# A change to a kernel

A Trainium2 kernel in raw Bass. Each change is traced through the code before it is run; then its result is given, and at the end why.

## The inputs

From the reference program:

~~~python
D_MODEL = 1024
BATCH = 1
SEQ = 2048
DEPTH = 2
CHUNK = 64
D_MIX = D_MODEL
HEAD_DIM = 64
ATT_WIDTH = D_MIX // 2
ATT_HEADS = ATT_WIDTH // HEAD_DIM
ATT_KV_HEADS = ATT_HEADS // 4
ATT_GROUP = ATT_HEADS // ATT_KV_HEADS
KV_WIDTH = ATT_KV_HEADS * HEAD_DIM
WINDOW = 128
WINDOW_CHUNKS = WINDOW // CHUNK
POOL_WIDTH = D_MIX // 4
POOL_WINDOWS = (2, 4, 8, 16)
POOL_GROUPS = len(POOL_WINDOWS)
POOL_GROUP_DIM = POOL_WIDTH // POOL_GROUPS
RET_WIDTH = D_MIX // 4
RET_HEADS = RET_WIDTH // HEAD_DIM
ROPE_BASE = 10000.0
IN_SIZES = (ATT_WIDTH, KV_WIDTH, KV_WIDTH, POOL_WIDTH, RET_WIDTH, RET_WIDTH, RET_WIDTH, RET_WIDTH)
D_IN = sum(IN_SIZES)
IN_SPLITS = [int(s) for s in np.cumsum(IN_SIZES)[:-1]]
N_EXPERTS = 32
N_EXPERT_GROUPS = 8
EXPERTS_PER_GROUP = N_EXPERTS // N_EXPERT_GROUPS
TOP_K = 2
D_EXPERT = D_MODEL // 2
EPS = 1e-6
kernel_name = "hybrid_swa_pool_retention_grouped_moe"
_drawn_inputs = setup_inputs
def setup_inputs(seed: int = 0) -> dict:
    key = jax.random.key(seed)
    ks = jax.random.split(key, 16)
    f32 = jnp.float32
    n = lambda k, shape, sc: jax.random.normal(k, shape, f32) * sc
    return {
        "x": n(ks[0], (BATCH, SEQ, D_MODEL), 1.0),
        "norm_mix": 1.0 + n(ks[1], (DEPTH, D_MODEL), 0.1),
        "w_in": n(ks[2], (DEPTH, D_MODEL, D_IN), D_MODEL ** -0.5),
        "q_norm": 1.0 + n(ks[3], (DEPTH, HEAD_DIM), 0.1),
        "k_norm": 1.0 + n(ks[4], (DEPTH, HEAD_DIM), 0.1),
        "sinks": n(ks[5], (DEPTH, ATT_HEADS), 0.5),
        "pool_w": n(ks[6], (DEPTH, POOL_GROUPS, POOL_GROUP_DIM, POOL_GROUP_DIM), POOL_GROUP_DIM ** -0.5),
        "pool_scale": 1.0 + n(ks[7], (DEPTH, POOL_WIDTH), 0.1),
        "w_out": n(ks[8], (DEPTH, D_MIX, D_MODEL), 0.5 * D_MIX ** -0.5),
        "norm_ffn": 1.0 + n(ks[9], (DEPTH, D_MODEL), 0.1),
        "router_w": n(ks[10], (D_MODEL, N_EXPERTS), D_MODEL ** -0.5),
        "router_b": n(ks[11], (N_EXPERTS,), 0.01),
        "w_gate": n(ks[12], (DEPTH, N_EXPERTS, D_MODEL, D_EXPERT), D_MODEL ** -0.5),
        "w_up": n(ks[13], (DEPTH, N_EXPERTS, D_MODEL, D_EXPERT), D_MODEL ** -0.5),
        "w_down": n(ks[14], (DEPTH, N_EXPERTS, D_EXPERT, D_MODEL), 0.5 * D_EXPERT ** -0.5),
    }
def setup_inputs(seed=0):
    import zlib
    import numpy as np
    out = dict(_drawn_inputs(seed))
    spreads = {}
    factors = {'sinks': 6.636}
    for name, (base, spread) in spreads.items():
        noise = np.random.default_rng([zlib.crc32(name.encode()), seed]).standard_normal(out[name].shape)
        drawn = base * np.exp(spread * noise) if base else spread * noise
        out[name] = __import__('jax').numpy.asarray(drawn.astype(out[name].dtype))
    for name, factor in factors.items():
        out[name] = (out[name] * factor).astype(out[name].dtype)
    return out
~~~

## The kernel

This version passes the check below. Parts that the changes do not touch are left out, as marked.

~~~python
from contextlib import ExitStack
import numpy as np
import concourse.bass as bass
from concourse import mybir
P = 128
SEQ, D, DEPTH = 2048, 1024, 2
TILES = SEQ // P
DC = D // P
DIN = 2048
HD = 64
QW, KVW, UW, RW = 512, 128, 256, 256
Q0, K0, V0 = 0, QW, QW + KVW
# ... lines 13 to 15 left out
NE, DE = 32, 512
FC = DE // P
NT = 168
WIDTHS = (P,) + (NT,) * 3 + (155,) * 3 + (150,) * 3 + (145,) + (140,) * 3 + (135,) * 3 + (130,) + (P,) * 14
# ... lines 20 to 28 left out
ROUNDS = -(-SEQ // NT)
STRIDE = ROUNDS * NT
# ... lines 31 to 42 left out
X = mybir.AxisListType.X
# ... lines 44 to 52 left out
def constant_arrays():
# ... lines 54 to 73 left out
    put("thr", np.tile(np.arange(ROUNDS), (P, 1)))
# ... lines 75 to 77 left out
    put("per_width", np.tile(1.0 / np.array(WIDTHS), (P, 1)))
    put("offset", np.tile((1.015 + FIRST * (np.arange(32) == 0)) / np.array(WIDTHS), (P, 1)))
# ... lines 80 to 86 left out
    scale = np.concatenate([gamma[None] ** at, gamma[None] ** -at * HD ** -0.5], 1)
# ... lines 88 to 101 left out
    both = lambda a: np.concatenate([a, a], 1)[:, :, None]
# ... lines 103 to 114 left out
def program(nc, x, small, w_in, w_out, w_gate, w_up, w_down, consts_d, rot_d, pads_d, out):
# ... lines 116 to 119 left out
    with ExitStack() as ctx:
        def sb(name, cols, dt=F32):
            return ctx.enter_context(nc.sbuf_tensor(name, [P, cols], dt))
        def sem(name):
            return ctx.enter_context(nc.semaphore(name))
        bank = [ctx.enter_context(nc.psum_tensor(f"bank{i}", [P, 512], F32)) for i in range(8)]
        bA, bB, bC, bD, bE, bF, bIP0, bIP1 = bank
        bIP = [bIP0, bIP1]
        cst = sb("cst", NCONST)
        def const(name, p0=0, p1=P):
            at, n = CONSTS[name]
            return cst[p0:p1, at:at + n]
        ident, before, ones, causal = (const(n) for n in ("ident", "before", "ones", "causal"))
# ... lines 133 to 143 left out
        gffn8 = par[:, 572:580]
        qgs = sb("qgs", 1)
        base = sb("base", 32)
        rounds = sb("rounds", 1, I32)
# ... lines 148 to 151 left out
        order = sb("order", 32, I32)
        chosen = sb("chosen", 1, I32)
        keyed = sb("keyed", 32)
        stat = sb("stat", 64)
        rf = [stat[:, 62 + k:63 + k] for k in range(2)]
        newton = sb("newton", 48)
        tok = sb("tok", 2)
# ... lines 159 to 173 left out
        keys, hot_keys, ranks, count = sq[:, 0:32], sq[:, 32:96], sq[:, 96:98], sq[:, 98:102]
# ... lines 175 to 196 left out
        r32, oh1, oh2, pick, slots, junk = (part("mix", 32) for _ in range(6))
# ... lines 198 to 201 left out
        spots = [rt[0].rearrange("p n h d -> p (n h d)")[:, P * k:P * k + P] for k in range(2)]
        by_column = [proj[0][:, D * k:D * k + D] for k in range(2)]
        sloti = [sb(f"sloti{b}", 2, I32) for b in range(2)]
        pay = [sb(f"pay{b}", 4, I32) for b in range(2)]
# ... lines 206 to 209 left out
        piece = part("moe", NE * GMAX).bitcast(I32).rearrange("p (i g) -> p i g", i=NE)
# ... lines 211 to 216 left out
        xf_full, xq_full = sem("xf_full"), sem("xq_full")
        x_stored, h_stored, table_clear = sem("x_stored"), sem("h_stored"), sem("table_clear")
        w_full = [[sem(f"w_full{g}{b}") for b in range(2)] for g in range(3)]
# ... lines 220 to 225 stand in the diff
        sumsq_f, rf_ready, hT_ready = sem("sumsq_f"), sem("rf_ready"), sem("hT_ready")
        proj_psum, proj_ready = sem("proj_psum"), sem("proj_ready")
        qk_ready, rope_ready, pe_qkrT = sem("qk_ready"), sem("rope_ready"), sem("pe_qkrT")
# ... lines 229 to 243 left out
        slots_free = sem("slots_free")
        rounds_ready, keys_ready, pe_order = sem("rounds_ready"), sem("keys_ready"), sem("pe_order")
        gu_done, down_done = sem("gu_done"), sem("down_done")
        x_turned, xT_ready = sem("x_turned"), sem("xT_ready")
# ... lines 248 to 257 left out
        def xT_at(b, w):
            return xT_all[b].rearrange("p (n w) -> p n w", n=DC)[:, :, 0:w]
        def windows(tile, at, n, stride, w):
            g = -(-w // 32)
            step = w // g
            first = tile[:, at:at + 32]
# ... lines 264 to 268 left out
        def wait_alone(e, s, value):
            e.wait_ge(s, value)
            e.sem_inc(passed, 1)
# ... lines 272 to 283 left out
        def read_rounds(e, l):
            wait_alone(e, rounds_ready, l + 1)
# ... lines 286 to 289 left out
        def _(e):
# ... lines 291 to 293 left out
            with e.Fori(0, DEPTH) as l:
                h0 = e.snap(halves)
                def load_x(dst, full, t):
                    with e.If(l == 0):
                        e.dma_start(dst, x[rows(t), :]).then_inc(full, 16)
                    with e.Else():
                        e.dma_start(dst, out[rows(t), :]).then_inc(full, 16)
# ... lines 301 to 317 left out
                wait_alone(e, down_done, h0 * 2 + 1)
# ... lines 319 to 324 left out
                wait_alone(e, down_done, h0 * 2 + 2)
                with e.If(l > 0):
                    load_par()
                    wait_alone(e, x_adds, h0 * 2 + 1)
# ... lines 329 to 352 left out
                def step(s, b, front, back, tail):
                    t0 = l * TILES + s
                    if s == TILES:
# ... lines 356 to 358 left out
                        e.dma_start(tab[:, 0, 0, :], table[bass.ds(e.snap(chosen0 * STRIDE), P), :]).then_inc(early_in, 16)
# ... lines 360 to 362 left out
                    if tail:
                        wait_alone(e, h2n_ready, t0 - 1)
                        if s == TILES:
                            wait_alone(e, rows0_in, h0 + 16)
# ... lines 367 to 383 left out
                def load_weights(i, b, n=None):
                    for g in range(2):
                        for k, w in enumerate((w_gate, w_up)):
                            src = w[bass.ds(l, 1), bass.ds(i, 1), :, :].rearrange("o u (p d) f -> p (o u d) f", d=DC)
                            e.dma_start(wexp[:, b, g, k * 2048:(k + 1) * 2048].rearrange("p (d f) -> p d f", d=4),
                                        src[:, 4 * g:4 * g + 4, :]).then_inc(w_full[g][b], 16)
                    if n is not None:
                        wait_alone(e, down_done, n + 1)
                    for k in range(2):
                        src = w_down[bass.ds(l, 1), bass.ds(i, 1), k * 256:(k + 1) * 256, :]
                        e.dma_start(wexp[:, b, 2, k * 2048:(k + 1) * 2048].rearrange("p (f c) -> p f c", f=2),
                                    src.rearrange("o u (f p) c -> p (o u f) c", p=P)).then_inc(w_full[2][b], 16)
                steps(e, step)
                def load_table(i, slot, full):
                    w, g = WIDTHS[i], GROUPS[i]
                    for a in range(4):
                        e.dma_start(tab[32 * a:32 * a + w // g, i, 0:g, :], table[bass.ds(slot, w), :].rearrange(
                            "(g s) c -> s g c", g=g)).then_inc(full, 16)
                    if BY_ROWS[i]:
# ... lines 403 to 409 stand in the diff
                    h = e.snap(halves)
                    wait_alone(e, x_adds, h * 2 + 1)
                    def expert(i, half, b, w):
# ... lines 413 to 429 stand in the diff
                    e.reg_add(halves, halves, NE // 2)
            wait_alone(e, x_adds, e.snap(halves) * 2 + 1)
            e.wait_ge(x_stored, DEPTH * TILES * 16)
# ... lines 433 to 436 left out
        def _(e):
# ... lines 438 to 458 left out
            with e.Fori(0, DEPTH) as l:
                def step(s, b, front, back, tail):
# ... lines 461 to 467 left out
                    if front:
# ... lines 469 to 471 left out
                        dst = rk.rearrange("p (h k d) -> p h k d", h=8, k=2)
# ... lines 473 to 513 left out
                        e.tensor_tensor(dT[b], dT[b], uT[:, :, 16:], ALU.subtract).then_inc(pool_ready, 1)
# ... lines 515 to 522 left out
                    if tail:
                        wait_alone(e, slots_ready, t0 - 1)
                        for k in range(2):
                            e.indirect_dma_start(
                                table, bass.IndirectOffsetOnAxis(ap=sloti[b][:, k:k + 1].bitcast(U32), axis=0),
                                pay[b][:, 2 * k:2 * k + 2], None).then_inc(slots_written, 16)
                        wait_alone(e, slots_written, (t0 - 1) * 32)
                        e.nop().then_inc(slots_free, 1)
# ... lines 531 to 535 left out
                with e.Fori(0, R) as r:
# ... lines 537 to 546 left out
                    def gather(i, b, w):
# ... lines 548 to 552 left out
                        wait_alone(e, tab_full[i % 4], (turn * tables_to(NE - 4 + i % 4) + tables_to(i)) * 16)
# ... lines 554 to 595 left out
        def _(e):
# ... lines 597 to 602 left out
            with e.Fori(0, DEPTH) as l:
# ... lines 604 to 606 left out
                def sumsq_front(s, b):
                    e.wait_ge(xf_full, (l * TILES + s + 1) * 16)
                    a(squares, xf, ACT.Square, accum_out=stat[:, 0:1]).then_inc(sumsq_f, 1)
                def scale_win(n):
                    for d in range(DC):
# ... lines 612 to 615 left out
                        a(win[:, n, d], win[:, n, d], ACT.Copy, scale=gmix8[:, d:d + 1]).then_inc(win_scaled, 1)
# ... lines 617 to 624 left out
                def step(s, b, front, back, tail):
                    t0 = l * TILES + s
                    o = 1 - b
                    if back:
# ... lines 629 to 632 left out
                        a(kTr[:, :, :, o], bD[:, 0:256].rearrange("p (g c n) -> p g c n", g=2, c=2), ACT.Copy,
                          scale=kg).then_inc(qkT_ready, 1)
                        e.wait_ge(proj_ready, t0 * 4)
                        a(eg, proj[o][:, RG0:RG0 + RW], ACT.Exp, scale=-1.0).then_inc(exp_gate, 1)
                    if front:
# ... lines 638 to 642 left out
                        a(proj[b][:, 0:512], bIP0[:, :], ACT.Copy, scale=rf[b]).then_inc(proj_ready, 1)
# ... lines 644 to 647 left out
                    if back:
                        e.wait_ge(neg_max, t0)
                        for k in range(2):
                            for g in range(4):
                                n = 4 * k + g
                                a(pr[:, k, g], (bC, bD)[k][:, g * P:(g + 1) * P], ACT.Exp, bias=stat[:, 16 + n:17 + n],
                                  scale=1.0, accum_out=stat[:, 24 + n:25 + n])
                        a(stat[:, 40:48], stat[:, 32:40], ACT.Exp).then_inc(exp_done, 1)
                    if front:
# ... lines 657 to 660 left out
                        a(proj[b][:, 512:768], bIP1[:, 0:256], ACT.Copy, scale=rf[b]).then_inc(proj_ready, 1)
                        if isinstance(s, int) and s == 1:
                            folded(1)
                    def router():
                        e.wait_ge(pe_parts, t0 - 1)
                        a(logits4, bA[:, 0:P], ACT.Copy).then_inc(parts_read, 1)
                        e.wait_ge(r2_ready, t0 - 1)
                        e.wait_ge(pe_router, t0 - 1)
                        a(es, bA[:, 256:288], ACT.Exp, scale=stat[:, 1:2]).then_inc(exp_router, 1)
                    def sumsq_new(s, o):
                        e.wait_ge(x_new, (l * TILES + s) * 2)
                        a(squares, xr[o], ACT.Square, accum_out=stat[:, 4:5]).then_inc(sumsq_2, 1)
                    def h2T_in():
                        e.wait_ge(pe_h2T, l * 2 + s - TILES + 1)
                        a(h2T[:, 4:8], bB[:, :].rearrange("p (d n) -> p d n", d=4), ACT.Copy).then_inc(h2T_half, 1)
# ... lines 676 to 682 left out
                    if tail and not back:
                        own = xr[1 - TILES % 2]
                        a(by_column[1].rearrange("p (d a i) -> p a d i", a=4, d=DC), own.rearrange("p (a d i) -> p a d i", a=4, d=DC),
                          ACT.Copy, scale=stat[:, 5:6]).then_inc(columns_ready, 1)
                        a(hq, own, ACT.Copy, scale=stat[:, 5:6]).then_inc(h2n_ready, 1)
# ... lines 688 to 692 left out
                    if front:
# ... lines 694 to 696 left out
                        a(rfb, bA[:, 384:512], ACT.Copy).then_inc(rfb_ready, 1)
                        e.wait_ge(proj_psum, t0 * 4 + 3)
                        a(proj[b][:, 1024:1536], bIP0[:, :], ACT.Copy, scale=rf[b]).then_inc(proj_ready, 1)
# ... lines 700 to 707 left out
                    if front:
                        e.wait_ge(proj_psum, t0 * 4 + 4)
                        a(proj[b][:, 1536:2048], bIP1[:, :], ACT.Copy, scale=rf[b]).then_inc(proj_ready, 1)
                    if back:
                        e.wait_ge(pe_pv, t0)
                        a(mixT[:, 0:4].rearrange("p j n -> p (j n)"), bF[:, :], ACT.Copy).then_inc(attn_ready, 1)
                        if s == TILES:
                            router()
                            e.wait_ge(h2n_ready, t0 - 1)
                            a(by_column[0].rearrange("p (d a i) -> p a d i", a=4, d=DC), h2n.rearrange("p (a d i) -> p a d i", a=4, d=DC),
                              ACT.Copy).then_inc(columns_ready, 1)
                        if s != TILES - 1:
                            sumsq_new(s, o)
# ... lines 721 to 728 stand in the diff
                wait_alone(e, h_stored, (l + 1) * TILES * 16)
                wait_alone(e, x_stored, (l + 1) * TILES * 16)
                with e.Fori(0, R) as r:
                    h = e.snap(halves)
                    turn = e.snap(turns)
                    with e.If(r > 0):
                        rows0_in_columns(turn)
                    def y_scale(i, b):
                        if BY_ROWS[i]:
# ... lines 738 to 742 left out
                            for k in range(2):
                                if k == 0:
                                    e.wait_ge(down_half, turn * TURN_ROWS + sum(BY_ROWS[:i + 1]))
                                else:
                                    e.wait_ge(down_done, h * 2 + i + 3)
                                a(ysb[b][:, 512 * k:512 * k + 512], (bF, bIP0)[k][:, :], ACT.Copy,
                                  scale=weight.bitcast(F32)).then_inc(y_scaled, 1)
# ... lines 750 to 752 left out
                        for g in range(GROUPS[i]):
                            y = ysb[b][:, g * PIECE:(g + 1) * PIECE]
                            a(y, y, ACT.Copy, scale=tab[:, i, g, 1:2].bitcast(F32)).then_inc(y_scaled, 1)
                    def expert(i, half, b, w):
# ... lines 757 to 761 left out
                        a(sgm[:, 0:2], bC[:, 0:3 * w].rearrange("p (k n) -> p k n", n=w)[:, 0::2], ACT.Silu).then_inc(silu_done, 1)
# ... lines 763 to 766 left out
                    y_scale(NE - 1, 1)
                    e.reg_add(halves, halves, NE // 2)
                    e.reg_add(turns, turns, 1)
        @block.vector
        def _(e):
            v = nc.vector
            e.nop().then_inc(rank_read, 1)
            e.nop().then_inc(slots_free, 2)
            e.nop().then_inc(gu_done, 4)
            e.nop().then_inc(down_done, 2)
            e.nop().then_inc(y_turned, 1)
            halves = e.alloc_register("dve_halves")
            e.reg_mov(halves, 0)
            turns = e.alloc_register("dve_turns")
# ... lines 781 to 797 stand in the diff
            def bc(ap, shape):
                return ap.to_broadcast(shape)
            def norm_front(l, s, b):
                e.wait_ge(sumsq_f, l * TILES + s + 1)
                rstd(rf[b], stat[:, 0:1], D)
                v.tensor_scalar(diag[b], ident, rf[b], None, ALU.mult).then_inc(rf_ready, 1)
            e.wait_ge(consts_full, 16)
            with e.Fori(0, DEPTH) as l:
                e.wait_ge(par_full, (l + 1) * 16)
                v.tensor_tensor(rw, rw, bc(gffn8.unsqueeze(2), [P, DC, NE]), ALU.mult)
                v.tensor_tensor(pw, pw, bc(pscale.unsqueeze(2), [P, 2, P]), ALU.mult).then_inc(maps_ready, 1)
                v.tensor_scalar(qgs[:, :], qg, HD ** -0.5, None, ALU.mult)
                v.tensor_copy(base[:, :], const("slot0"))
# ... lines 811 to 816 left out
                e.wait_ge(x_adds, e.snap(halves) * 2 + 1)
                hT_of(0)
                norm_front(l, 0, 0)
                def norm_2(s, o):
# ... lines 821 to 823 left out
                    v.tensor_scalar(stat[:, 1:2], stat[:, 5:6], -1.0, None, ALU.mult).then_inc(r2_ready, 1)
# ... lines 825 to 830 left out
                    v.tensor_scalar(h2n, xr[o], stat[:, 5:6], None, ALU.mult).then_inc(h2n_ready, 1)
# ... lines 832 to 837 left out
                def step(s, b, front, back, tail):
# ... lines 839 to 883 left out
                    if back:
# ... lines 885 to 895 left out
                        v.tensor_tensor(pr.rearrange("p a g n -> p (a g) n"), pr.rearrange("p a g n -> p (a g) n"),
                                        bc(stat[:, 24:32].unsqueeze(2), [P, 8, P]), ALU.mult).then_inc(probs_ready, 1)
                    if front and has_next(s):
                        norm_front(l, s + 1, o)
                    if back:
                        e.wait_ge(pe_ykv, t0)
                        v.tensor_tensor(kv, bB[:, 0:128].rearrange("p (j e) -> p j e", j=2), state[o], ALU.add)
                        e.drain().then_inc(kvd_read, 1)
                        v.tensor_tensor(state[b], kv, bc(const("gamma").unsqueeze(2), [P, 2, HD]), ALU.mult)
                        e.wait_ge(ysq_ready, t0)
                        v.tensor_reduce(stat[:, 48:52], ysq.rearrange("p a j e -> p (a j) e"), X, ALU.add)
                        e.drain()
                        rstd(stat[:, 48:52], stat[:, 48:52], HD)
                        for k in range(2):
                            v.tensor_tensor(z[:, k], (bE, bF)[k][:, 256:384].rearrange("p (h e) -> p h e", h=2),
                                            bc(stat[:, 48 + 2 * k:50 + 2 * k].unsqueeze(2), [P, 2, HD]), ALU.mult)
                        e.drain().then_inc(z_ready, 1)
# ... lines 913 to 920 stand in the diff
                    if s == TILES:
                        pick_experts(l, s)
                    if front:
# ... lines 924 to 926 left out
                        v.tensor_reduce(stat[:, 52:62], sq.rearrange("p (h d) -> p h d", h=10), X, ALU.add)
                        e.drain()
                        rstd(stat[:, 52:62], stat[:, 52:62], HD)
                        v.tensor_tensor(qn.rearrange("p (h d) -> p h d", h=8), proj[b][:, 0:512].rearrange("p (h d) -> p h d", h=8),
                                        bc(stat[:, 52:60].unsqueeze(2), [P, 8, HD]), ALU.mult)
                        for k in range(2):
                            v.tensor_tensor(kn.rearrange("p (g k d) -> p g k d", g=2, k=2)[:, :, k],
                                            proj[b][:, 512:640].rearrange("p (h d) -> p h d", h=2),
                                            bc(stat[:, 60:62].unsqueeze(2), [P, 2, HD]), ALU.mult)
# ... lines 936 to 967 left out
                def pick_experts(l, s):
                    e.wait_ge(exp_router, l * TILES + s - 1)
                    v.tensor_scalar(es, es, 1.0, None, ALU.add)
                    e.drain()
                    v.reciprocal(sc, es)
                    e.drain()
                    v.tensor_tensor(bi, sc, rb, ALU.add)
                    e.drain()
                    of4 = bi.rearrange("p (g k) -> p g k", g=8)
                    other, own = bc(of4.unsqueeze(2), [P, 8, 4, 4]), bc(of4.unsqueeze(3), [P, 8, 4, 4])
                    b4 = bi.rearrange("p (g k j) -> p g k j", g=8, k=2)
                    v.tensor_tensor(g2, b4[:, :, :, 0], b4[:, :, :, 1], ALU.max)
                    v.tensor_tensor(g2n, b4[:, :, :, 0], b4[:, :, :, 1], ALU.min)
                    v.tensor_tensor(rivals[:, :, :, 4:8], other, own, ALU.is_equal)
                    e.drain()
                    v.tensor_tensor(g8[0], g2[:, :, 0], g2[:, :, 1], ALU.max)
                    v.tensor_tensor(g8[1], g2[:, :, 0], g2[:, :, 1], ALU.min)
                    v.tensor_tensor(g8[2], g2n[:, :, 0], g2n[:, :, 1], ALU.max)
                    v.tensor_tensor(rivals[:, :, :, 0:4], other, own, ALU.is_gt)
                    e.drain()
                    v.tensor_tensor(g8[1], g8[1], g8[2], ALU.max)
                    v.tensor_tensor(rivals[:, :, :, 4:8], rivals[:, :, :, 4:8],
                                    bc(const("ahead").rearrange("p (j k) -> p j k", j=4).unsqueeze(1), [P, 8, 4, 4]), ALU.mult)
                    e.drain()
                    v.tensor_tensor(g8[0], g8[0], g8[1], ALU.add)
                    v.tensor_reduce(losses, rivals.rearrange("p g j k -> p (g j) k"), X, ALU.add)
                    e.drain()
                    first_of(g8[0], 8, stat[:, 2:3], g8[3], const("rev8"))
                    hot = bc(g8[3].unsqueeze(2), [P, 8, 4])
                    by_group = lambda t: t.rearrange("p (g k) -> p g k", g=8)
                    v.scalar_tensor_tensor(out=by_group(pick), in0=by_group(losses), scalar=2.0, in1=hot,
                                           op0=ALU.is_lt, op1=ALU.mult).then_inc(picks_ready, 1)
                    for k, oh in enumerate((oh1, oh2)):
                        v.scalar_tensor_tensor(out=by_group(oh), in0=by_group(losses), scalar=float(k), in1=hot,
                                               op0=ALU.is_equal, op1=ALU.mult)
                    e.drain()
                def weigh_experts():
                    v.tensor_tensor_reduce(junk, oh1, sc, 1.0, 0.0, ALU.mult, ALU.add, stat[:, 6:7])
                    e.drain()
                    v.tensor_tensor_reduce(junk, oh2, sc, 1.0, 0.0, ALU.mult, ALU.add, stat[:, 7:8])
                    e.drain()
                    v.tensor_tensor(stat[:, 3:4], stat[:, 6:7], stat[:, 7:8], ALU.add)
                    e.drain()
                    v.reciprocal(stat[:, 3:4], stat[:, 3:4])
# ... lines 1012 to 1022 stand in the diff
                    if s == TILES + 1:
                        spot(1)
                    v.tensor_tensor(base[:, :], bank[:, 416:448], base[:, :], ALU.add)
                    v.tensor_tensor_reduce(junk, oh1, slots, 1.0, 0.0, ALU.mult, ALU.add, slotf[:, 0:1])
# ... lines 1027 to 1032 stand in the diff
                    v.tensor_tensor(first_pick, first_hot, pick, ALU.mult)
                    e.drain()
                    v.scalar_tensor_tensor(out=r32, in0=slots, scalar=1.0, in1=first_pick, op0=ALU.add, op1=ALU.mult)
                    e.drain()
                    v.tensor_reduce(first_at[:, 1:2], r32, X, ALU.add)
                    e.drain()
                    v.tensor_scalar(spots[k], bF[:, 0:P], first_at[:, 0:1], first_at[:, 1:2], ALU.add, ALU.is_equal).then_inc(spots_ready, 1)
                def choose():
                    v.tensor_tensor(junk, const("slot0"), base[:, :], ALU.subtract)
                    e.drain()
                    v.scalar_tensor_tensor(out=r32, in0=junk, scalar=32.0, in1=const("place32"), op0=ALU.mult, op1=ALU.add)
                    e.drain()
                    v.tensor_reduce(ranks[:, 0:1], r32, X, ALU.max)
                    e.drain()
                    v.scalar_tensor_tensor(out=junk, in0=r32, scalar=ranks[:, 0:1], in1=const("place32"),
                                           op0=ALU.is_equal, op1=ALU.mult)
                    v.scalar_tensor_tensor(out=keyed[:, :], in0=r32, scalar=ranks[:, 0:1], in1=const("first"),
                                           op0=ALU.is_equal, op1=ALU.mult)
# ... lines 1051 to 1060 left out
                v.tensor_tensor(base[:, :], base[:, :], const("slot0"), ALU.subtract)
# ... lines 1062 to 1064 left out
                v.tensor_tensor_reduce(junk, keys[:, :], ident[:, 0:32], 1.0, 0.0, ALU.mult, ALU.add, ranks[:, 0:1])
                e.drain()
                v.tensor_scalar(junk, keys[:, :], ranks[:, 0:1], None, ALU.is_gt)
                e.drain()
                v.tensor_reduce(ranks[:, 1:2], junk, X, ALU.add)
                e.drain()
                for k, what in enumerate((ranks[:, 0:1], const("token"))):
                    v.scalar_tensor_tensor(out=hot_keys[:, 32 * k:32 * k + 32], in0=const("place32"), scalar=ranks[:, 1:2],
                                           in1=bc(what, [P, 32]), op0=ALU.is_equal, op1=ALU.mult)
                e.drain().then_inc(keys_ready, 1)
# ... lines 1075 to 1099 stand in the diff
                    h = e.snap(halves)
                    turn = e.snap(turns)
                    def x_in(i, n, b, w):
                        xT = xT_at(b, w)
# ... lines 1104 to 1112 left out
                        v.tensor_tensor(xT, xT, bc(gffn8.unsqueeze(2), [P, DC, w]), ALU.mult).then_inc(xT_ready, 1)
                    def y_turn(i, n, b, w):
                        e.wait_ge(down_done, n + 3)
# ... lines 1116 to 1143 left out
        def _(e):
# ... lines 1145 to 1148 left out
            mm = nc.tensor.matmul
# ... lines 1150 to 1152 left out
            with e.Fori(0, DEPTH) as l:
                e.wait_ge(y_turned, e.snap(halves) * 2 + 1)
                e.wait_ge(par_full, (l + 1) * 16)
                def step(s, b, front, back, tail):
                    t0 = l * TILES + s
                    o = 1 - b
                    first = isinstance(s, int) and s == 1
                    def chunk(n, part=(0, DC)):
# ... lines 1161 to 1171 left out
                        if n == 1:
                            for d in range(DC):
                                if not (back or tail):
                                    e.wait_ge(win_scaled, l * DC * 4 + n * DC + d + 1)
                                mm(bIP1[:, 0:256], hT[:, d], win[:, 1, d, 0:256], start=(d == 0), stop=(d == DC - 1),
                                   skip_group_check=True)
# ... lines 1178 to 1189 left out
                    def rank(t0, bank=bE):
                        e.wait_ge(picks_ready, t0 - 1)
                        mm(bank[:, 384:416], before, pick, start=True, stop=True)
                        mm(bank[:, 416:448], ones, pick, start=True, stop=True).then_inc(pe_rank, 1)
                    def h2T_turn(o):
                        for d in range(DC):
                            dst = (bA, bB)[d // 4][:, (d % 4) * P:(d % 4) * P + P]
# ... lines 1197 to 1221 left out
                    def router_fold():
                        e.wait_ge(parts_read, t0 - 1)
                        mm(bA[:, 256:288], logits4, const("fold"), start=True, stop=True).then_inc(pe_router, 1)
# ... lines 1225 to 1258 left out
                    if back:
                        e.wait_ge(qkT_ready, t0)
                        for g in range(2):
                            for c in range(2):
                                for a in range(2):
# ... lines 1264 to 1266 left out
                                    dst = (bC, bD)[a]
# ... lines 1268 to 1288 left out
                    if tail and not back:
# ... lines 1290 to 1292 left out
                        mm(bF[:, 0:P], ones, causal, start=True, stop=True).then_inc(pe_numbers, 1)
# ... lines 1294 to 1301 left out
                    if front:
# ... lines 1303 to 1305 left out
                        mm(bA[:, 384:512], ones, diag[b], start=True, stop=True).then_inc(pe_rfb, 1)
# ... lines 1307 to 1335 left out
                    if back:
# ... lines 1337 to 1339 left out
                        for g in range(2):
                            for c in range(2):
                                for a in range(2):
                                    ph = slice(64 * a, 64 * a + 64)
                                    val = (v0w[o] if c == 0 else proj[o][:, V0:V0 + KVW])[:, 64 * g:64 * g + 64]
                                    dst = bF[ph, :].rearrange("p (j n) -> p j n", j=4)[:, 2 * g:2 * g + 2, 64 * c:64 * c + 64]
# ... lines 1346 to 1352 left out
                    if back and s < TILES - 1:
                        for k in range(2):
                            e.wait_ge(proj_ready, t0 * 4 + 3 + k)
                            project(t0, o, k, (0, DC))
                            if k == 0 and tail:
                                rank(t0)
                    elif s == TILES:
# ... lines 1360 to 1365 left out
                    elif tail:
                        if not back:
                            rows_turn(e.snap(turns))
                            add_spots(0)
                            e.wait_ge(rank_read, t0 - 1)
                            rank(t0)
                            add_spots(1).then_inc(pe_rows0, 1)
                def rows_turn(turn):
                    wait_alone(e, rows0_in, turn * 16 + 16)
                    for d in range(DC):
                        dst = (bC, bD)[d // 4][:, d % 4 * P:d % 4 * P + P]
                        for a in range(4):
                            at = a * PIECE + d * 32
                            j = mm(dst[32 * a:32 * a + 32], rows0[:, at:at + 32], ident, start=(d % 4 == 0), stop=True,
                                   skip_group_check=True)
                    return j
                def add_spots(k):
                    e.wait_ge(columns_ready, l * 2 + k + 1)
                    e.wait_ge(spots_ready, l * 2 + k + 1)
                    for d in range(DC):
                        j = mm((bC, bD)[d // 4][:, d % 4 * P:d % 4 * P + P], by_column[k][:, d * P:d * P + P], spots[k], start=False, stop=True, skip_group_check=True)
                    return j
                steps(e, step)
                e.wait_ge(keys_ready, l + 1)
                mm(bB[:, 0:64], ones, hot_keys[:, :], start=True, stop=True).then_inc(pe_order, 1)
                e.wait_ge(x_new, (l + 1) * TILES * 2)
                wait_alone(e, rank_read, (l + 1) * TILES + 1)
                def turn_of(h, turn):
                    def hidden(b, f, k, d, w):
                        xT = xT_at(b, w)
                        lhs = wexp[:, b, d // 4, k * 2048 + d % 4 * 512 + f * P:k * 2048 + d % 4 * 512 + f * P + P]
                        start = d == 0 and k == 0 and f != 1
                        return mm(gu_at(f, k, w), lhs, xT[:, d, 0:w], start=start, stop=(d == DC - 1), skip_group_check=True)
# ... lines 1399 to 1413 stand in the diff
                                    j = hidden(b, f, k, d, w)
                            if f >= 2:
                                j.then_inc(gu_done, 1)
                        e.wait_ge(y_turned, n + 1)
                        wait_alone(e, w_full[2][b], (h + half + 1) * 32)
                        if BY_ROWS[i]:
                            for f, k in ((0, 0), (1, 0), (0, 1), (1, 1), (2, 0), (3, 0), (2, 1), (3, 1)):
# ... lines 1421 to 1423 left out
                                j = mm((bF, bIP0)[k][:, :], hTm[:, f, 0:w], columns[:, 2 * k:2 * k + 2], start=(f == 0), stop=(f == FC - 1))
                                if f == FC - 1:
                                    j.then_inc(down_done if k else down_half, 1)
                            return
                        for f in range(FC):
                            if f != 2:
                                wait_alone(e, hid_ready, n * 3 + (1, 2, 2, 3)[f])
                            for d in range(DC):
                                lhs = wexp[:, b, 2, f * D + d * P:f * D + d * P + P]
                                dst = (bF, bIP0, bIP1)[d // 3][:, (d % 3) * w:(d % 3) * w + w]
                                j = mm(dst, lhs, hTm[:, f, 0:w], start=(f == 0 and d % 3 == 0), stop=(f == FC - 1), skip_group_check=True)
                        j.then_inc(down_done, 1)
# ... lines 1436 to 1457 left out
    arrays.update((name, by_quarters(inputs[name], 2)) for name in ("w_gate", "w_up"))
# ... lines 1459 to 1467 left out
~~~

## The check

Each version is built for the chip and then run in the instruction-level simulator with its race detector on. The run must end, and the outputs must be finite and agree with the reference within bounds. A version can fail by a data race, a semaphore race, a deadlock, NaN or inf, wrong values, a read of memory that it has not written, or a refusal by the build. The simulator fills memory that was never written with NaN and refuses most reads of bytes that still belong to an earlier tile.

## Change 1, to the kernel above

~~~diff
--- before.py
+++ after.py
@@ -220,6 +220,7 @@
         tab_full = [sem(f"tab_full{j}") for j in range(4)]
         slots_written, added = sem("slots_written"), sem("added")
         gathered = [sem(f"gathered{b}") for b in range(2)]
+        order_ready = sem("order_ready")
         early_in, spots_ready, pe_numbers, columns_ready = sem("early_in"), sem("spots_ready"), sem("pe_numbers"), sem("columns_ready")
         tab0_in, rows0_in, chosen_ready, down_half = sem("tab0_in"), sem("rows0_in"), sem("chosen_ready"), sem("down_half")
         pe_rows0, xT_part = sem("pe_rows0"), sem("xT_part")
@@ -403,7 +404,11 @@
                         e.dma_start(tab[:, i, GMAX - 1, :], table[bass.ds(slot, P), :]).then_inc(full, 16)
                 def load_table0(slot):
                     e.dma_start(tab0[:, :], table[bass.ds(slot, P), :]).then_inc(tab0_in, 16)
+                wait_alone(e, order_ready, l + 1)
+                second = e.value_load(order[0:1, 1:2], min_val=0, max_val=NE - 1)
                 wait_alone(e, slots_written, (l + 1) * TILES * 32)
+                load_table(1, e.snap(second * STRIDE), tab_full[1])
+                load_weights(second, 1, h0 * 2 + 1)
                 load_table0(e.snap(e.value_load(chosen[0:1, 0:1], min_val=0, max_val=NE - 1) * STRIDE))
                 R = read_rounds(e, l)
                 with e.Fori(0, R) as r:
@@ -413,17 +418,19 @@
                         n = h * 2 + i
                         wait_alone(e, gu_done, n * 2 + 2)
                         if i == 0:
-                            first = e.value_load(order[0:1, 0:1], min_val=0, max_val=NE - 1)
-                            slot = e.snap(first * STRIDE + r * w)
                             with e.If(r > 0):
-                                load_table0(slot)
+                                first = e.value_load(order[0:1, 0:1], min_val=0, max_val=NE - 1)
+                                load_table0(e.snap(first * STRIDE + r * w))
+                                following = e.value_load(order[0:1, 1:2], min_val=0, max_val=NE - 1)
+                                load_table(1, e.snap(following * STRIDE + r * WIDTHS[1]), tab_full[1])
+                                load_weights(first, b, n)
+                            return
                         if i < NE - 1:
                             following = e.value_load(order[0:1, i + 1:i + 2], min_val=0, max_val=NE - 1)
                             load_table(i + 1, e.snap(following * STRIDE + r * WIDTHS[i + 1]), tab_full[(i + 1) % 4])
-                        if i == 0:
+                        if i == 1:
                             with e.If(r > 0):
-                                wait_alone(e, down_done, n + 1)
-                                load_weights(first, b)
+                                load_weights(e.value_load(order[0:1, 1:2], min_val=0, max_val=NE - 1), b, n)
                         else:
                             load_weights(e.value_load(order[0:1, i:i + 1], min_val=0, max_val=NE - 1), b, n)
                     experts(expert)
@@ -721,8 +728,8 @@
                 steps(e, step)
                 def rows0_in_columns(turn):
                     e.wait_ge(pe_rows0, turn + 1)
-                    for d in range(4, DC):
-                        a(xT_at(0, P)[:, d], bD[:, (d - 4) * P:(d - 3) * P], ACT.Copy, scale=gffn8[:, d:d + 1])
+                    for d in range(4):
+                        a(xT_at(0, P)[:, d], bC[:, d * P:(d + 1) * P], ACT.Copy, scale=gffn8[:, d:d + 1])
                     e.drain().then_inc(xT_part, 1)
                 rows0_in_columns(e.snap(turns))
                 R = read_rounds(e, l)
@@ -781,17 +788,22 @@
             e.reg_mov(turns, 0)
             def rstd(dst, src, n):
                 w = dst.shape[1]
-                val, y, t = newton[:, 0:w], newton[:, 16:16 + w], newton[:, 32:32 + w]
+                val, y, t, half = newton[:, 0:w], newton[:, 16:16 + w], newton[:, 32:32 + w], newton[:, 15:16]
                 v.tensor_scalar(val, src, 1.0 / n, EPS, ALU.mult, ALU.add)
                 e.drain()
                 v.tensor_scalar(t.bitcast(I32), val.bitcast(I32), 1, None, ALU.logical_shift_right)
+                if w == 1:
+                    v.tensor_scalar(half, val, -0.5, None, ALU.mult)
                 e.drain()
                 v.tensor_scalar(y.bitcast(I32), t.bitcast(I32), -1.0, float(0x5f3759df), ALU.mult, ALU.add)
                 e.drain()
                 for k in range(3):
-                    v.tensor_tensor(t, y, y, ALU.mult)
-                    e.drain()
-                    v.scalar_tensor_tensor(out=t, in0=t, scalar=-0.5, in1=val, op0=ALU.mult, op1=ALU.mult)
+                    if w == 1:
+                        v.scalar_tensor_tensor(out=t, in0=y, scalar=y, in1=half, op0=ALU.mult, op1=ALU.mult)
+                    else:
+                        v.tensor_tensor(t, y, y, ALU.mult)
+                        e.drain()
+                        v.scalar_tensor_tensor(out=t, in0=t, scalar=-0.5, in1=val, op0=ALU.mult, op1=ALU.mult)
                     e.drain()
                     v.scalar_tensor_tensor(out=dst if k == 2 else y, in0=t, scalar=1.5, in1=y, op0=ALU.add, op1=ALU.mult)
                     e.drain()
@@ -913,8 +925,10 @@
                     if s == TILES:
                         h2T_in()
                         norm_2(TILES - 1, b)
-                    if tail and s != TILES:
+                    if tail and s < TILES:
                         route(l, s, b)
+                    elif s > TILES:
+                        pick_experts(l, s)
                     if back:
                         e.wait_ge(pe_ycT, t0)
                         v.tensor_copy(mixT[:, 6:8].rearrange("p j n -> p (j n)"), bE[:, 0:256]).then_inc(ycT_ready, 1)
@@ -1012,11 +1026,14 @@
                     e.drain()
                 def place(l, s, b, bank=bE):
                     t0 = l * TILES + s
-                    e.wait_ge(slots_free, t0 - 1)
-                    v.tensor_scalar(pay[b][:, :].bitcast(F32).rearrange("p (k c) -> p k c", k=2)[:, :, 1], stat[:, 6:8],
-                                    stat[:, 3:4], None, ALU.mult)
-                    v.tensor_copy(pay[b][:, :].rearrange("p (k c) -> p k c", k=2)[:, :, 0], tok[:, :])
-                    e.drain()
+                    def pay_in():
+                        e.wait_ge(slots_free, t0 - 1)
+                        v.tensor_scalar(pay[b][:, :].bitcast(F32).rearrange("p (k c) -> p k c", k=2)[:, :, 1], stat[:, 6:8],
+                                        stat[:, 3:4], None, ALU.mult)
+                        v.tensor_copy(pay[b][:, :].rearrange("p (k c) -> p k c", k=2)[:, :, 0], tok[:, :])
+                        e.drain()
+                    if s <= TILES:
+                        pay_in()
                     e.wait_ge(pe_rank, t0 - 1)
                     v.tensor_tensor(slots, bank[:, 384:416], base[:, :], ALU.add)
                     e.drain()
@@ -1027,6 +1044,9 @@
                     e.drain()
                     v.tensor_tensor_reduce(junk, oh2, slots, 1.0, 0.0, ALU.mult, ALU.add, slotf[:, 1:2])
                     e.drain().then_inc(rank_read, 1)
+                    if s > TILES:
+                        weigh_experts()
+                        pay_in()
                     v.tensor_copy(sloti[b][:, :], slotf).then_inc(slots_ready, 1)
                     v.tensor_scalar(tok[:, :], tok[:, :], float(4 * P), None, ALU.add)
                 def spot(k):
@@ -1075,25 +1095,25 @@
                 def rows0_in_columns(turn):
                     xT0 = xT_at(0, P)
                     e.wait_ge(pe_rows0, turn + 1)
-                    v.tensor_tensor(xT0[:, 0:4], bC[:, :].rearrange("p (d n) -> p d n", d=4),
-                                    bc(gffn8[:, 0:4].unsqueeze(2), [P, 4, P]), ALU.mult).then_inc(xT_ready, 1)
+                    v.tensor_tensor(xT0[:, 4:8], bD[:, :].rearrange("p (d n) -> p d n", d=4),
+                                    bc(gffn8[:, 4:8].unsqueeze(2), [P, 4, P]), ALU.mult).then_inc(xT_ready, 1)
                     e.drain().then_inc(x_turned, 1)
+                e.wait_ge(pe_order, l + 1)
+                v.tensor_copy(order[:, :], bB[:, 32:64]).then_inc(order_ready, 1)
+                v.tensor_scalar(junk, bB[:, 0:32], 1.0 / 32, None, ALU.mult)
+                e.drain()
+                v.tensor_tensor(junk, junk, const("per_width"), ALU.mult)
+                e.drain()
+                v.tensor_tensor(junk, junk, const("offset"), ALU.subtract)
+                e.drain()
+                v.tensor_reduce(count[:, 0:1], junk, X, ALU.max)
+                e.drain()
+                v.tensor_scalar(junk[:, 0:ROUNDS], const("thr"), count[:, 0:1], None, ALU.is_lt)
+                e.drain()
+                v.tensor_reduce(count[:, 1:2], junk[:, 0:ROUNDS], X, ALU.add)
+                e.drain()
+                v.tensor_copy(rounds[:, :], count[:, 1:2]).then_inc(rounds_ready, 1)
                 rows0_in_columns(e.snap(turns))
-                e.wait_ge(pe_order, l + 1)
-                v.tensor_copy(order[:, :], bB[:, 32:64])
-                v.tensor_scalar(junk, bB[:, 0:32], 1.0 / 32, None, ALU.mult)
-                e.drain()
-                v.tensor_tensor(junk, junk, const("per_width"), ALU.mult)
-                e.drain()
-                v.tensor_tensor(junk, junk, const("offset"), ALU.subtract)
-                e.drain()
-                v.tensor_reduce(count[:, 0:1], junk, X, ALU.max)
-                e.drain()
-                v.tensor_scalar(junk[:, 0:ROUNDS], const("thr"), count[:, 0:1], None, ALU.is_lt)
-                e.drain()
-                v.tensor_reduce(count[:, 1:2], junk[:, 0:ROUNDS], X, ALU.add)
-                e.drain()
-                v.tensor_copy(rounds[:, :], count[:, 1:2]).then_inc(rounds_ready, 1)
                 R = read_rounds(e, l)
                 wait_alone(e, h_stored, (l + 1) * TILES * 16)
                 with e.Fori(0, R) as r:
@@ -1399,15 +1419,18 @@
                     def expert(i, half, b, w):
                         n = h * 2 + i
                         hTm = at_width(hTm_all, w)
-                        e.wait_ge(xT_ready, n + 1)
                         if i == 0:
                             wait_alone(e, xT_part, turn + 1)
+                        else:
+                            e.wait_ge(xT_ready, n + 1)
                         wait_alone(e, w_full[0][b], (h + half + 1) * 32)
                         for d in range(4):
                             for k in range(2):
                                 for f in range(FC):
                                     hidden(b, f, k, d, w)
                         wait_alone(e, w_full[1][b], (h + half + 1) * 32)
+                        if i == 0:
+                            wait_alone(e, xT_ready, n + 1)
                         for f in range(FC):
                             for k in range(2):
                                 for d in range(4, DC):
~~~

### Trace

1. Hunks in order.
 - Semaphore `order_ready` is added.
 - Sync: before the round loop it waits `order_ready`, loads table 1 (`tab[:,1]`, `tab_full[1]`) and expert 1's weights (`wexp[:,1]`, `w_full[g][1]`). In the loop, experts 0 and 1 load weights only for r > 0.
 - Scalar: `rows0_in_columns` now reads bC and writes xT chunks 0..3; before, it read bD and wrote 4..7.
 - `rstd`: a fused path for w == 1, with `half` in `newton[:,15:16]`.
 - Vector step: s > TILES calls `pick_experts` only; `place` then runs `weigh_experts` and `pay_in` after `rank_read`.
 - Vector: `rows0_in_columns` reads bD and writes chunks 4..7. The order and rounds block moves ahead of it.
 - PE: expert 0 waits `xT_part` first, and `xT_ready` only before chunks 4..7.

2. Sync preload of weights. Does `wexp[:,1]` still have a reader? Initially `down_done` is 2. The old path waited on `gu_done` at `n*2+2`, which for i = 1 is 4h+4, met once all earlier experts are done. The preload comes after `wait_alone(e, down_done, h0 * 2 + 2)`, and its third part waits on n+1 = h0*2+2 again, so layer l-1's experts have finished. Counts: at r = 0 each `w_full[g][1]` gets 32 from the preload, and expert 1 wants (h+0+1)*32. At r > 0 the load is issued inside `If`. One load per round either way. Any alias of `wexp` with the mixing phase is in lines left out. However, `order_ready` follows `pe_order`, and PE issues that matmul after all its steps, so PE's earlier matmuls have completed.

3. Table 1. It reads `table` after `wait_alone(e, slots_written, (l + 1) * TILES * 32)`, so the DRAM rows are written. `tab_full[1]` still gets one load of expert 1 per turn. Expert 1's later body loads table 2 as before. Expert 0's `return` skips the old table and weight loads; at r > 0 they are inside the `If`, and at r = 0 the old body issued only table 1's, which the preload did. No load is lost or doubled.

4. Who writes `order` before sync reads it? `v.tensor_copy(order[:, :], bB[:, 32:64]).then_inc(order_ready, 1)` carries the increment on the producer itself, and sync waits l+1. In the chain, PE gives `pe_order` after `keys_ready`; vector gives `keys_ready` before this code; nothing there needs sync's new preload. No cycle.

5. `rstd` with w = 1. `val` is column 0, y is 16, t is 32 and `half` is 15, while the widest caller uses 0..9. `half` is written after the drain behind `val` and is first used two drains later. y serves as tensor and as [P,1] scalar after a drain. The result is y*y*(-0.5 val), the same quantity. For k = 2 `dst` is written and drained. The arithmetic holds.

6. Router tail, s = 17. `pick_experts` leaves oh1, oh2 and sc. `place` waits for `pe_rank`, forms slots, runs `spot(1)`, then slotf, then `drain().then_inc(rank_read, 1)`. `weigh_experts` reads oh1, oh2 and sc, which `spot` does not write (it uses r32, first_pick and spots). Its trailing `e.drain()` after the reciprocal puts stat[:,3:4] ahead of `pay_in`. `slots_ready` still follows both the payload and sloti. For s = 16, `pay_in` runs where it did. Sound.

7. Vector's moved block. It reads bB after `pe_order`; `rounds_ready` follows the reads. `count` and `junk` were already used next to the xT writes. The bD read now comes after `rounds_ready`:
`... .then_inc(rounds_ready, 1)` then `rows0_in_columns(e.snap(turns))`.
Before, the bC read and `xT_ready` preceded `rounds_ready`, so any engine holding R at round 0 had passed vector's PSUM read. That ordering is gone.

8. PE at expert 0, n = 0, turn = 0. Chunks 0..3 of xT come from scalar, which drains before `xT_part`, so the SBUF reads are covered. Chunks 4..7 wait on `xT_ready`, which vector raises on its multiply. SBUF is ordered.

9. Which PSUM does PE write between the two waits? `hidden(b, f, k, d, w)` for d 0..3 writes every `gu_at(f, k, w)`. The table of `gu_at` is left out. Printed facts:
 - `bC[:, 0:3 * w]` holds three of the eight results, with entries 0 and 2 going to Silu.
 - Eight results at w = 128 need 4096 bytes a partition, and at w = 168 they need 5376 bytes, three banks at three per bank.
 - `start` is true for f = 0, 2, 3 at k = 0, which is three banks.
 - Down projection has bF, bIP0 and bIP1.
 - Before the experts PE waits on `rank_read` to (l+1)*TILES+1, the guard of bE, since `rank(t0, bank=bE)` puts the last counts there.
 So bC and apparently bE belong to the hidden results. The remaining bank in that run is bD.

10. Is bD's read by vector ordered before those matmuls? Vector reads `bD[:, :]` in `rows0_in_columns` and signals `xT_ready` and then `x_turned`. PE's visible waits between its `pe_order` matmul and chunk 0 are `x_new`, `rank_read`, the rounds value if PE reads it, `xT_part` (scalar, bC only) and `w_full[0][0]`. None follows vector's bD read, which is issued after `rounds_ready`. The first one that does, `wait_alone(e, xT_ready, n + 1)`, stands behind 32 matmuls. With f = 2 or f = 3 in bD, the d = 0, k = 0 matmul overwrites the rows being read. The Trainium skill's PSUM page also makes a TensorE write beside a VectorE read of one bank and quadrant a collision.

11. Later rounds. At r > 0 scalar and vector again split bC and bD after `pe_rows0`, and expert 0 again waits on `xT_part` alone, so the same gap repeats. The old top-of-expert pair, `xT_ready` and `xT_part`, covered both banks; now only bC is covered.

12. Weighing. Preload counts, `order`, `rstd` and the router split all close. The one exposed access is vector's read of bD against expert 0's first hidden matmuls. It rests on `gu_at` using bD, which the bank accounting and the `rank_read` guard suggest but no printed line proves. If the hidden results avoid bD, the version should pass. If they use it, the race detector should meet it at layer 0, round 0. The forecast is a data race on that PSUM bank.

Verdict before the run: it fails with a data race (chance of passing: 40 in 100).

### Result

The version failed with a data race.

~~~text
PsumBankConflict: PSUM bank conflict (core 0): DVE READ(bank3) and the earlier PE WRITE(bank3) both use PSUM bank 3, partitions 0-31, and nothing orders them: the earlier instruction is PE instruction #2177 and engine DVE is only synchronized with PE instructions through #2166.
Prior Instruction I-16122 :  PE Matmult out=[dt.float32@bank3_set+128:[[512, 128], [1, 128]]] in=[dt.float32@arena_set+6336:[[26440, 128], [1, 128]], dt.float32@wts_set+768:[[24576, 128], [1, 128]]] start_tensor_calc=False stop_tensor_calc=False tile_size=(128, 128) tile_position=(0, 0) 
Current Instruction I-11530 : DVE TensorTensor wait:S[pe_rows0]>=R[DVE_tmp_11527] out=[dt.float32@arena_set+6912:[[26440, 128], [192, 4], [1, 128]]] in=[dt.float32@bank3_set:[[512, 128], [1, 512]], dt.float32@par_set+576:[[580, 128], [1, 4], [0, 128]]] op=AluOpType.mult  update:S[xT_ready]++1
~~~

## Trying a fix

Step 10 found it: bank3 is bD. I-11530 is vector's four-chunk read. PE #2177, beyond #2166, is the hidden matmul for d = 1, k = 0, f = 2. Expert 0 must wait for `xT_ready` before any hidden matmul; waiting before chunks 4..7 is too late.

~~~diff
--- before.py
+++ after.py
@@ -1420,8 +1420,7 @@
                         n = h * 2 + i
                         hTm = at_width(hTm_all, w)
+                        e.wait_ge(xT_ready, n + 1)
                         if i == 0:
                             wait_alone(e, xT_part, turn + 1)
-                        else:
-                            e.wait_ge(xT_ready, n + 1)
                         wait_alone(e, w_full[0][b], (h + half + 1) * 32)
                         for d in range(4):
@@ -1430,6 +1429,4 @@
                                     hidden(b, f, k, d, w)
                         wait_alone(e, w_full[1][b], (h + half + 1) * 32)
-                        if i == 0:
-                            wait_alone(e, xT_ready, n + 1)
                         for f in range(FC):
                             for k in range(2):
~~~

`xT_ready` rises on vector's multiply out of bD, and `xT_part` follows scalar's drained reads of bC, so both banks are read before expert 0 writes, in every round. Vector's read needs only `pe_rows0`, already given by PE, so no cycle arises, and its reads of bB are covered too. The counts stay. The risk left is the earlier table 1 load, whose slot may overlap storage in left-out lines still used beside the rounds arithmetic. Chance of passing: 77 in 100.

The patched version passed the check.

The pass confirms that, with `xT_ready` awaited before expert 0's hidden matmuls, no checked conflict is left; the patched version was not run on a chip. The patch cures the fault and returns PE's waits to their order before the change. It gives up one part: starting chunks 0 to 3 before vector's half is ready. The preload, `rstd`, the router tail and the moved rounds block stay; no run tested them alone. The risk named for table 1 did not show. Before round 0 vector's read also stands behind its wait on `pe_order`, in the moved block, and not only behind `pe_rows0`; PE gives `pe_order` before expert 0's waits, so there is still no cycle.

## Why change 1 failed

The deciding rule, in the message and on the Trainium skill's PSUM page alike: two engines' accesses to one bank and quadrant need an order. Before the change, PE waited on both `xT_ready` and `xT_part` before any hidden matmul, so both banks had been read.

On a chip overlap raises PSUM_COLLISION, and a later read would see overwritten rows; how often the timing allows it is not run.

The trace in hindsight. The forecast was right. Step 10 decided it, and the result settles its open doubt: `gu_at`, whose table is left out, does place hidden results in bD. Step 9 reached that by bank accounting and the `rank_read` guard, an inference. The d = 0, k = 0 matmul of step 10 stands before the reported one in PE's order and is exposed in the same way; the message pairs the read with the later d = 1 matmul, which accumulates (`start_tensor_calc=False`). Step 11's repeat in later rounds was not shown by the failing run. Step 2's possible alias of `wexp` rested on left-out lines. Its reading of the old `gu_done` wait is too strong: the semaphore starts at 4 and gains 2 per expert, so `n * 2 + 2` is met when all earlier experts but the one just before have finished their hidden matmuls. That is enough for gate and up weights in two buffers, and the preload does not rest on it, since it follows the `down_done` wait.

To carry over. When a semaphore wait is moved below some matmuls because their SBUF operands are already covered, check whether that wait also protected a PSUM bank those matmuls write while another engine is still reading it.
